# A change to a kernel

A Trainium2 kernel in raw Bass. Each change is traced through the code before it is run; then its result is given, and at the end why.

## The inputs

From the reference program:

~~~python
D_MODEL = 1024
BATCH = 1
SEQ = 256
DEPTH = 1
DEC_BATCH = 8
DEC_SEQ = 4
PAST_LEN = 2048
PAGE_SIZE = 128
POOL_WINDOWS = (2, 4, 8, 16)
POOL_GROUPS = len(POOL_WINDOWS)
POOL_GROUP_DIM = 128
POOL_DIM = POOL_GROUPS * POOL_GROUP_DIM
POOL_BUF = max(POOL_WINDOWS) - 1
N_HEADS = 8
HEAD_DK = 128
HEAD_DV = 128
QK_DIM = N_HEADS * HEAD_DK
V_DIM = N_HEADS * HEAD_DV
CONV_WIDTH = 4
CONV_DIM = 2 * QK_DIM + V_DIM
DELTA_CHUNK = 64
N_GROUPS = 4
EXPERTS_PER_GROUP = 8
N_EXPERTS = N_GROUPS * EXPERTS_PER_GROUP
TOP_K = 2
D_EXPERT = 256
IN_DIM = POOL_DIM + CONV_DIM + 2 * N_HEADS + V_DIM + 2 * D_MODEL
SPLITS = [int(s) for s in np.cumsum([POOL_DIM, CONV_DIM, N_HEADS, N_HEADS, V_DIM, D_MODEL])]
EPS = 1e-6
kernel_name = 'hybrid_pool_gdn_hmoe_step'
_drawn_inputs = setup_inputs
def setup_inputs(seed: int = 0) -> dict:
    key = jax.random.key(seed)
    ks = jax.random.split(key, 28)
    f32 = jnp.float32
    L = DEPTH
    def nrm(k, shape, scale):
        return jax.random.normal(k, shape, f32) * scale
    dt = jax.random.uniform(ks[11], (L, N_HEADS), f32, 0.001, 0.1)
    return {
        'x_prompt': nrm(ks[0], (BATCH, SEQ, D_MODEL), 1.0),
        'x_sample': nrm(ks[1], (DEC_BATCH, DEC_SEQ, D_MODEL), 1.0),
        'cache_pool': nrm(ks[2], (L, DEC_BATCH, POOL_BUF, POOL_DIM), 1.0),
        'cache_conv': nrm(ks[3], (L, DEC_BATCH, CONV_WIDTH - 1, CONV_DIM), 1.0),
        'state_delta': nrm(ks[4], (L, DEC_BATCH, N_HEADS, HEAD_DK, HEAD_DV), 0.3),
        'norm1_w': 1.0 + nrm(ks[5], (L, D_MODEL), 0.02),
        'w_in': nrm(ks[6], (L, D_MODEL, IN_DIM), D_MODEL ** -0.5),
        'w_pool': nrm(ks[7], (L, POOL_GROUPS, POOL_GROUP_DIM, POOL_GROUP_DIM), POOL_GROUP_DIM ** -0.5),
        'pool_scale': 1.0 + nrm(ks[8], (L, POOL_DIM), 0.1),
        'w_conv': nrm(ks[9], (L, CONV_WIDTH, CONV_DIM), CONV_WIDTH ** -0.5),
        'a_log': jnp.log(jax.random.uniform(ks[10], (L, N_HEADS), f32, 1.0, 16.0)),
        'dt_bias': jnp.log(jnp.expm1(dt)),
        'o_norm_w': 1.0 + nrm(ks[12], (L, HEAD_DV), 0.02),
        'w_branch_pool': nrm(ks[13], (L, POOL_DIM, D_MODEL), POOL_DIM ** -0.5),
        'w_branch_delta': nrm(ks[14], (L, V_DIM, D_MODEL), V_DIM ** -0.5),
        'w_out': nrm(ks[15], (L, D_MODEL, D_MODEL), D_MODEL ** -0.5),
        'norm2_w': 1.0 + nrm(ks[16], (L, D_MODEL), 0.02),
        'w_router_group': nrm(ks[17], (L, D_MODEL, N_GROUPS), D_MODEL ** -0.5),
        'b_router_group': nrm(ks[18], (L, N_GROUPS), 0.01),
        'w_router_expert': nrm(ks[19], (L, D_MODEL, N_GROUPS, EXPERTS_PER_GROUP), D_MODEL ** -0.5),
        'b_router_expert': nrm(ks[20], (L, N_GROUPS, EXPERTS_PER_GROUP), 0.01),
        'w_gate': nrm(ks[21], (L, N_EXPERTS, D_MODEL, D_EXPERT), D_MODEL ** -0.5),
        'w_up': nrm(ks[22], (L, N_EXPERTS, D_MODEL, D_EXPERT), D_MODEL ** -0.5),
        'w_down': nrm(ks[23], (L, N_EXPERTS, D_EXPERT, D_MODEL), D_EXPERT ** -0.5),
        'final_norm_w': 1.0 + nrm(ks[24], (D_MODEL,), 0.02),
    }
def setup_inputs(seed=0):
    import zlib
    import numpy as np
    out = dict(_drawn_inputs(seed))
    spreads = {}
    factors = {'b_router_expert': 5.374, 'final_norm_w': 2.856}
    for name, (base, spread) in spreads.items():
        noise = np.random.default_rng([zlib.crc32(name.encode()), seed]).standard_normal(out[name].shape)
        drawn = base * np.exp(spread * noise) if base else spread * noise
        out[name] = __import__('jax').numpy.asarray(drawn.astype(out[name].dtype))
    for name, factor in factors.items():
        out[name] = (out[name] * factor).astype(out[name].dtype)
    return out
~~~

## The kernel

This version passes the check below. Parts that the changes do not touch are left out, as marked.

~~~python
from contextlib import ExitStack
import concourse.bass as bass
from concourse import mybir
F32 = mybir.dt.float32
I32 = mybir.dt.int32
U32 = mybir.dt.uint32
ALU = mybir.AluOpType
ACT = mybir.ActivationFunctionType
AX = mybir.AxisListType
P = 128
D = 1024
KD = D // P
TP = 256
BD, TD = 8, 4
TS = BD * TD
T = TP + TS
TILES = [P, P, TS]
NT = len(TILES)
H = 8
DK = 128
NG = 4
PBUF = 15
CW = 4
NQKV = 3 * H
POOL_C, QKV_C = 0, NG * P
AB_C = QKV_C + NQKV * P
Z_C = AB_C + 2 * H
GATE_C = Z_C + H * P
NE, NGR, EPG = 32, 4, 8
FE = 256
QE = 4
CAP = P // QE
# ... lines 33 to 39 stand in the diff
EPS = 1e-6
SLOT = 8 * 256
RA = 6
PROJ = ([QKV_C + P * c for c in range(NQKV)] + [POOL_C + P * g for g in range(NG)]
        + [Z_C + P * h for h in range(H)] + [GATE_C + P * m for m in range(2 * KD)])
N_V, N_POOL, N_Z, N_GATE, N_PROJ = 2 * H, NQKV, NQKV + NG, NQKV + NG + H, len(PROJ)
IN_ITEMS = N_PROJ // 2
BP_ITEMS, BD_ITEMS, WO_ITEMS = 2, 4, 4
A_ITEMS = IN_ITEMS + BP_ITEMS + BD_ITEMS + WO_ITEMS
QKV_FAST, Z_FAST = range(1, NQKV // 2), range(N_Z // 2, N_GATE // 2)
FAST = (*QKV_FAST, *Z_FAST)
SQUARES_AT = (2, 4, 7, 8)
HT, HK = T // 2, KD // 2
P1, P6, P5, P7, P2, P3, P4 = range(1, 8)
SUM2, SUM4, SUM7, SUM5, SUM6 = range(1, 6)
SLOT_OF = [i % 4 if i < Z_FAST.stop else (2, 3, 0, 1, 4, 5)[i % RA] if i < Z_FAST.stop + RA else i % RA for i in range(A_ITEMS)]
def loads_in(s, upto=A_ITEMS):
    return sum(1 for i in range(upto) if SLOT_OF[i] == s)
def sums_slot(i):
# ... lines 59 to 76 left out
TILE, HALF = 32, P // 2
# ... lines 78 to 99 left out
ORDER = (2, 0, 1)
LOGIT_BANK, RANK_BANK = {2: 6, 0: 7, 1: 6}, {2: 6, 0: 7, 1: 7}
PIECES = [(0, 0), (1, 0), (0, 1), (1, 1), (2, None)]
NY = len(PIECES)
LAST_PIECES = [(t, c) for half in range(2) for c in (2 * half, 2 * half + 1) for t in range(2)] + [(2, None)]
LAST_BACK = (0, 1, 4, 7)
PEEL = 2
FIRST_TURNS, TURN = 1 + NT + 2 * NT, 2 * NT + 1 + NT
def hybrid_step(nc, x_prompt, x_sample, cache_pool, cache_conv, state_delta, norm1_w, w_in, w_pool,
# ... lines 109 to 124 left out
    with ExitStack() as ctx:
# ... lines 126 to 130 left out
        arena = sb("arena", [P, ARENA])
# ... lines 132 to 141 left out
        X = low.take(2 * H * P)
# ... lines 143 to 151 left out
        St = X[:, 2 * 4 * P:2 * H * P].rearrange("p (h v) -> p h v", h=H)
# ... lines 153 to 170 left out
        at = T * 9 + 4 * 32
# ... lines 172 to 197 left out
        ident, ones, triU = [arena[:, kept_at + P * i:kept_at + P * i + P] for i in range(3)]
# ... lines 199 to 214 left out
        zb = X.rearrange("p (g r n) -> p g r n", g=SET, r=2)
# ... lines 216 to 220 left out
        Xc, Yt = by_tile(X[:, 0:2 * H * TILE], TILE), by_tile(X[:, 6 * H * TILE:8 * H * TILE], TILE)
        half = by_tile(X[:, 2 * H * TILE:6 * H * TILE], HALF)
# ... lines 223 to 226 left out
        sc = sb("sc", [P, 768])
        scat = [0]
        def scal(*dims):
# ... lines 230 to 232 left out
            v = sc[:, scat[0]:scat[0] + n]
            scat[0] += n
            assert scat[0] <= 768
            if len(dims) == 2:
                v = v.rearrange("p (a b) -> p a b", a=dims[0])
            return v
        ss1, rs1 = scal(NT), scal(NT)
        ab = scal(NT, 2 * H)
        beta, g_ = scal(NT, H), scal(NT, H)
        t1, t2, t3, t4 = scal(NT, H), scal(NT, H), scal(NT, H), scal(NT, H)
        Gc, Gl = scal(NT, H), scal(NT, H)
        rqk = scal(NT, 2 * H)
        rq, rk = rqk[:, :, 0:H], rqk[:, :, H:2 * H]
        brk, nber, kds, eGl = scal(NT, H), scal(NT, H), scal(NT, H), scal(NT, H)
        nGc = scal(NT, H)
        eGd = scal(H, BD)
        NQ = 7
        qsrc, q4 = scal(NQ * H).rearrange("p (n h) -> p n h", n=NQ), scal(NQ * 2).rearrange("p (n j) -> p n j", n=NQ)
# ... lines 251 to 256 stand in the diff
        U4 = sb("U4", [TS, TS])
        B4 = sb("B4", [TS, TS])
        S4 = sb("S4", [TS, TS])
        qk_at = base_b + KD * T
        b = Cut(qk_at)
        x2 = b.take(2 * D).rearrange("p (n d) -> p n d", n=2)
        x2s = b.take(D // 4)
        slots.append(b.take(SLOT))
        n2_room = b.take(SLOT)
        n2b, n2bs = n2_room[:, 0:D], n2_room[:, D:D + D // 4]
        assert b.at <= qk_at + NQKV * T
        slots.extend(b.take(SLOT) for _ in range(3))
        G = b.take(NT * P).rearrange("p (n s) -> p n s", n=NT)
        back = b.take(T)
        assert b.at <= work0 and len(slots) == N_SLOTS
        x2p = b.take(2 * D).rearrange("p (n k q) -> p n k q", n=2, k=KD)
        x2d = b.take(D // 4).rearrange("p (k q) -> p k q", k=KD)
        h2T = b.take(KD * T).rearrange("p (k t) -> p k t", k=KD)
        xgT_room = b.take(KD * P)
        xgT = xgT_room.rearrange("p (k t) -> p k t", k=KD)
        actT = b.take(FE).rearrange("p (c t) -> p c t", c=2)
        assert b.at <= b_end, (b.at, b_end)
        slots.append(h2T.rearrange("p k t -> p (k t)")[:, 0:SLOT])
        slots.append(b.take(SLOT))
        slots.append(n2_room)
        slots.append(arena[:, base_b:base_b + SLOT])
        slots.append(b.take(SLOT))
        assert b.at <= kept_at, (b.at, kept_at)
        sg = arena[:, base_b + SLOT:base_b + SLOT + FE]
        assert base_b + SLOT + FE <= qk_at
        act_ = h2T.rearrange("p k t -> p (k t)")[:, SLOT:SLOT + FE]
        fnb, fnbs = slots[SPARES[1]][:, 0:D], slots[SPARES[1]][:, D:D + D // 4]
        fn_row = slots[SPARES[2]][0:1, 0:D]
        wr_room = sb("wr", [P, KD * RW])
        wr = wr_room[:, :].rearrange("p (k n) -> p k n", k=KD)
        rb_ = sb("rb_", [P, RW])
        late_room = sb("late_room", [P, NT * 264 + 3 * P])
        r = late_room[:, 0:NT * 264].rearrange("p (t n) -> p t n", t=NT)
        mi = sb("mi", [P, NT, 16], U32)
        e0 = sb("e0", [P, NE])
        over = sb("over", [P, ROUNDS])
        more_i = sb("more_i", [P, 1], I32)
        strU, column_no, same_tok = [late_room[:, NT * 264 + P * i:NT * 264 + P * i + P] for i in range(3)]
        Gw = [late_room[:, P * i:P * i + P] for i in (4, 5)] + [wr_room[:, 0:P]]
        second = [wr_room[:, P:2 * P], strU, triU]
        dn_home = (late_room[:, 0:D // 2], sc[:, 256:256 + D // 2])
        def dn(at, n):
            half = at * 2 // D
            return dn_home[half][:, at - D // 2 * half:at - D // 2 * half + n]
        kept = sb("kept", [P, 3 * 2 * NT])
        w12, cf, cc = [kept[:, 2 * NT * i:2 * NT * i + 2 * NT].rearrange("p (t k) -> p t k", t=NT) for i in range(3)]
        place = sb("place", [P, 1])
        homes = [Sd[:, 0], Sd[:, 1], rows_d, rbd_room, late_room[:, 0:BD * P]] + [stage[:, BD * P * i:BD * P * i + BD * P] for i in range(3)]
        state = [v if i < 2 else (v.rearrange("p r h i -> p (r h i)") if i == 2 else v).rearrange("p (b v) -> p b v", b=BD)
                 for i, v in enumerate(homes)]
        rcat = [0]
        def rcut(*dims):
            n = 1
            for d in dims:
                n *= d
            v = r[:, :, rcat[0]:rcat[0] + n]
            rcat[0] += n
            assert rcat[0] <= r.shape[2]
            return v.rearrange("p t (a b) -> p t a b", a=dims[0]) if len(dims) == 2 else v
        lg, mxg, mxe, pen = rcut(RW), rcut(8), rcut(8), rcut(NGR)
# ... lines 322 to 328 stand in the diff
        tail_mid = sb_small[:, 5:7]
        def last_place(t, c):
            return x2s if t == 2 else x2[:, t, 256 * c:256 * c + 256]
        class Sems(dict):
            def __missing__(self, n):
                self[n] = sem(n)
                return self[n]
        S = Sems()
        ring_in = [sem(f"ring_in{i}") for i in range(N_SLOTS + 1)] + [S["x_in1"], S["x_in2"], sem("ring_in_base"), S["sd_out"]]
        def item_read(i):
            if i < IN_ITEMS:
                return S["proj"], product(i, P4) if i in FAST else chunk(2 * i + 1)
            i -= IN_ITEMS
            if i < BP_ITEMS:
                return S["bp_pe"], 4 * (i + 1)
            i -= BP_ITEMS
            if i < BD_ITEMS:
                return S["bd_pe"], delta_product(i, P4)
            return S["wo_pe"], len(WO_STEPS)
# ... lines 348 to 354 left out
        def added(i, k):
            return NT + len((SUM2, SUM4, SUM7, SUM5, SUM6)) * FAST.index(i) + k
        def weights_summed(i, k):
            return 1 + 4 * FAST.index(i) + k
# ... lines 359 to 393 left out
        def _(sp):
# ... lines 395 to 399 left out
            def diagonal_blocks():
# ... lines 401 to 413 left out
                sp.dma_start(X[:, 0:2 * H * TILE], x_image).then_inc(S["diag"], 16)
# ... lines 415 to 449 left out
            for i in range(A_ITEMS):
# ... lines 451 to 480 left out
                if i == RA + 13:
                    sp.wait_ge(S["memsets"], 1)
                    sp.dma_start(x_image, X[:, 0:2 * H * TILE]).then_inc(S["diag"], 16)
# ... lines 484 to 493 left out
                if i in STORE_AT:
                    store_states(STORE_AT.index(i))
# ... lines 496 to 527 left out
            part_load(1, w_up, QE + 1, SPARES[1])
            sp.wait_ge(S["bd_dve"], KD + 1)
            part_load(1, w_down, QE, EARLY_DOWN)
            for e, s in enumerate(ODD_GATES):
                sp.wait_ge(S["wo_pe"], WO_STEPS.index((1, WO_SLOTS.index(s))) + 1)
                part_load(1, w_gate, QE + e, s)
            part_load(1, w_up, QE + 3, SPARES[3])
            sp.wait_ge(S["xp_pool"], len(WO_STEPS))
            part_load(1, w_up, QE + 2, SPARES[2])
            sp.wait_ge(S["lgt"], NT)
            part_load(1, w_up, QE, SPARES[0])
            def pair_loads(i, ahead):
                first, then = (i % (QUADS // 2)) * (2 * QE), (ahead % (QUADS // 2)) * (2 * QE)
                gates(2 * i + 2, then, 0)
                if isinstance(i, int) and i == 0:
                    downs(1, first + QE)
                    ups(2, then)
                    gates(3, then + QE, 1)
                else:
                    ups(2 * i + 1, first + QE)
                    downs(2 * i + 1, first + QE)
                    gates(2 * i + 3, then + QE, 1)
# ... lines 550 to 556 left out
            last = ((end - 1) % (QUADS // 2)) * (2 * QE) + QE
# ... lines 558 to 573 left out
        def _(pool):
            chain = [0]
            def link(ins):
                chain[0] += 1
                ins.then_inc(S["pool_chain"], 1)
                pool.wait_ge(S["pool_chain"], chain[0])
            def fill(view, parts, pattern, base, mult, op, keep=1.0, other=0.0):
                link(nc.gpsimd.memset(view, keep))
                link(nc.gpsimd.affine_select(out=view, in_=view, compare_op=op, fill=other, base=base,
                                             pattern=pattern, channel_multiplier=mult))
            link(nc.gpsimd.memset(ident, 1.0))
            link(nc.gpsimd.memset(ones, 1.0))
            nc.gpsimd.affine_select(out=ident, in_=ident, compare_op=ALU.is_equal, fill=0.0, base=0,
                                    pattern=[[1, P]], channel_multiplier=-1).then_inc(S["masks"], 1)
            fill(triU, P, [[1, P]], 0, -1, ALU.is_ge)
            fill(above, P, [[1, P]], 0, -1, ALU.is_ge, 0.0, NEVER)
            for u in (U4, B4, S4):
                link(nc.gpsimd.memset(u[:, :], 1.0))
                v = u[:, :].rearrange("p (b t) -> p b t", t=TD)
                link(nc.gpsimd.affine_select(out=v, in_=v, compare_op=ALU.is_ge, fill=0.0, base=0,
                                             pattern=[[-TD, BD], [0, TD]], channel_multiplier=1))
                link(nc.gpsimd.affine_select(out=v, in_=v, compare_op=ALU.is_ge, fill=0.0, base=TD - 1,
                                             pattern=[[TD, BD], [0, TD]], channel_multiplier=-1))
            for u, b0 in ((U4, 0), (S4, -1)):
                link(nc.gpsimd.affine_select(out=u[:, :], in_=u[:, :], compare_op=ALU.is_ge, fill=0.0, base=b0,
                                             pattern=[[1, TS]], channel_multiplier=-1))
            link(nc.gpsimd.memset(lower, 1.0))
            link(nc.gpsimd.memset(lower[:, TILE // 2:TILE], 0.0))
            for q in range(7, 0, -1):
                v = lower[:, 0:TILE // 2]
                link(nc.gpsimd.affine_select(out=v, in_=v, compare_op=ALU.is_ge, fill=float(q % 2 == 0), base=-16 * q,
                                             pattern=[[0, TILE // 2]], channel_multiplier=1))
            link(nc.gpsimd.memset(bmask, 1.0))
            link(nc.gpsimd.affine_select(out=bmask, in_=bmask, compare_op=ALU.is_ge, fill=0.0, base=0,
                                         pattern=[[-TD, BD]], channel_multiplier=1))
            link(nc.gpsimd.affine_select(out=bmask, in_=bmask, compare_op=ALU.is_ge, fill=0.0, base=TD - 1,
                                         pattern=[[TD, BD]], channel_multiplier=-1))
            link(nc.gpsimd.memset(one_of_32, 0.0))
            link(nc.gpsimd.affine_select(out=one_of_32, in_=one_of_32, compare_op=ALU.not_equal, fill=1.0, base=0,
                                         pattern=[[1, 4], [-1, 32]], channel_multiplier=0))
            link(nc.gpsimd.memset(eye4, 0.0))
            for q in range(P // TS):
                link(nc.gpsimd.affine_select(out=eye4, in_=eye4, compare_op=ALU.not_equal, fill=1.0, base=-TS * q,
                                             pattern=[[-1, TS]], channel_multiplier=1))
            link(nc.gpsimd.iota(invc, pattern=[[1, 16]], base=1, channel_multiplier=0,
                                allow_small_or_imprecise_dtypes=True))
            link(nc.gpsimd.iota(e0[:, :], pattern=[[1, NE]], base=0, channel_multiplier=0,
                                allow_small_or_imprecise_dtypes=True))
            link(nc.gpsimd.iota(over[:, :], pattern=[[CAP, ROUNDS]], base=0, channel_multiplier=0,
                                allow_small_or_imprecise_dtypes=True))
            nc.gpsimd.iota(place[:, :], pattern=[[1, 1]], base=0, channel_multiplier=1,
                           allow_small_or_imprecise_dtypes=True).then_inc(S["masks"], 1)
# ... lines 626 to 633 left out
            def sum_weights(i):
# ... lines 635 to 638 left out
                before = [j for j in FAST if j < i and sums_slot(j) == sums_slot(i)]
                if before:
                    pool.wait_ge(S["proj"], product(before[-1], P4))
# ... lines 642 to 685 left out
            nc.gpsimd.memset(X, 0.0).then_inc(S["memsets"], 1)
# ... lines 687 to 690 left out
            nc.gpsimd.affine_select(out=xd, in_=xd, compare_op=ALU.not_equal, fill=1.0, base=0,
                                    pattern=[[1, 16], [-1, 16]], channel_multiplier=0).then_inc(S["memsets"], 1)
# ... lines 693 to 720 left out
            nc.gpsimd.memset(X[:, 2 * H * TILE:6 * H * TILE], 0.0).then_inc(S["memsets"], 1)
            pool.wait_ge(S["sub_done"], 1)
            for h in range(H):
                nc.gpsimd.tensor_tensor(state[h], state[h], eGd[:, h, :].unsqueeze(2).to_broadcast([P, BD, P]),
                                        ALU.mult).then_inc(S["sd_mul"], 1)
            def sum_delta_weights(j):
                item = IN_ITEMS + BP_ITEMS + j
                w = slots[SLOT_OF[item]].rearrange("p (k n) -> p k n", k=KD)
                a11, a12, a21, a22 = w[:, 0:HK, 0:P], w[:, HK:KD, 0:P], w[:, 0:HK, P:2 * P], w[:, HK:KD, P:2 * P]
                s1, s2, s3, s4 = [delta_sums(j)[:, i] for i in range(4)]
                pool.wait_ge(ring_in[SLOT_OF[item]], 16 * loads_in(SLOT_OF[item], item + 1))
                if j >= 2:
                    pool.wait_ge(S["bd_pe"], delta_product(j - 2, P4))
                nc.gpsimd.tensor_tensor(s1, a21, a22, ALU.add).then_inc(S["cols"], 1)
                pool.wait_ge(S["cols"], delta_summed(j, 1))
                nc.gpsimd.tensor_tensor(s2, s1, a11, ALU.subtract).then_inc(S["cols"], 1)
                nc.gpsimd.tensor_tensor(s3, a11, a21, ALU.subtract).then_inc(S["cols"], 1)
                pool.wait_ge(S["cols"], delta_summed(j, 2))
                nc.gpsimd.tensor_tensor(s4, a12, s2, ALU.subtract).then_inc(S["cols"], 1)
            pool.wait_ge(S["y_pe"], 3)
            pool.wait_ge(S["merge"], N_MERGE)
            sum_delta_weights(0)
# ... lines 743 to 748 stand in the diff
                link(nc.gpsimd.affine_select(out=same_tok[:, :], in_=same_tok[:, :], compare_op=ALU.not_equal, fill=1.0,
                                             base=shift, pattern=[[-1, P]], channel_multiplier=1))
            pool.wait_ge(S["misc_in"], 16 * 5)
            link(nc.gpsimd.memset(wr[:, :, NGR:8], 0.0))
            nc.gpsimd.memset(rb_[:, NGR:8], LOW).then_inc(S["cols"], 1)
            for j in range(1, BD_ITEMS):
                sum_delta_weights(j)
            pool.wait_ge(S["y_done"], N_Y)
            pool.wait_ge(S["nb_in"], 16 * 5)
            for n, (t, j) in enumerate(WO_STEPS):
                pool.wait_ge(S["wo_dve"], n + 1)
                if t == 2:
                    nc.gpsimd.tensor_tensor(x2d, x2s.rearrange("p (q k) -> p k q", k=KD), n2bs.rearrange("p (q k) -> p k q", k=KD),
                                            ALU.mult).then_inc(S["xp_pool"], 1)
                else:
                    cols = slice(256 * j, 256 * j + 256)
                    nc.gpsimd.tensor_tensor(x2p[:, t, :, TS * j:TS * j + TS], x2[:, t, cols].rearrange("p (q k) -> p k q", k=KD),
                                            n2b[:, cols].rearrange("p (q k) -> p k q", k=KD), ALU.mult).then_inc(S["xp_pool"], 1)
# ... lines 767 to 772 left out
        def _(act):
            chain = [0]
            def link(ins):
                chain[0] += 1
                ins.then_inc(S["act_chain"], 1)
                act.wait_ge(S["act_chain"], chain[0])
# ... lines 779 to 788 left out
            def x_root(t):
                act.wait_ge(S["sums"], ORDER.index(t) + 1)
# ... lines 791 to 1019 left out
            def step_square(n):
# ... lines 1021 to 1023 left out
                nc.scalar.activation(xgT_room[:, 256 * (n % 4):256 * (n % 4) + 256], src, ACT.Square,
# ... lines 1025 to 1034 left out
            def root(t):
                act.wait_ge(S["z_dve"], 2 * ORDER.index(t) + 1)
                nc.scalar.activation(rs1[:, t:t + 1], rs1[:, t:t + 1], ACT.Sqrt).then_inc(S["z_root"], 1)
            def scale_rows(t):
                act.wait_ge(S["z_dve"], 2 * ORDER.index(t) + 2)
# ... lines 1040 to 1135 left out
            before = end * (2 * NY) - NY
            def square(to, src, room, added):
                act.wait_ge(S["m_yadd"], before + added)
# ... lines 1139 to 1146 left out
            for t in range(2):
                square(lead[:, t:t + 1], x2[:, t, 0:512], xgT_room[:, 512 * t:512 * t + 512], 3 + t)
            act.wait_ge(S["m_dn1"], end * 2 + 1)
            nc.scalar.activation(dn(768, 256), ps[3][:, 0:256], ACT.Copy).then_inc(S["m_dnA"], 1)
            for j in range(4, 8):
                t, c = LAST_PIECES[j]
                act.wait_ge(S["wo_sq"], len(WO_STEPS) + 2)
                square((tail_mid if c == 2 else tail_sq)[:, t:t + 1], last_place(t, c),
                       xgT_room[:, 256 * (j - 4):256 * (j - 4) + 256], j + 1)
# ... lines 1156 to 1167 left out
        def _(pe):
# ... lines 1169 to 1172 left out
            def warm(n):
                for _ in range(n):
                    last = mm(ps[5][:, T:T + P], ones, ident, start=True, stop=True)
# ... lines 1176 to 1181 left out
            def scale_rows_out(t):
                m = TILES[t]
                pe.wait_ge(S["xn"], ORDER.index(t) + 2)
                mm(ps[t][:, T:T + m], ones[0:m, :], rs_diag[0:m, t, 0:m], start=True, stop=True).then_inc(S["x_t"], 1)
# ... lines 1186 to 1210 left out
            def block_product(to, left, right, first=True):
                for k in range(HK):
                    last = mm(to[:, 0:HT], left[:, k, :], right[:, k, :], start=(first and k == 0), stop=(k == HK - 1),
                              skip_group_check=True)
# ... lines 1215 to 1289 left out
            def decay_sums():
                bank = ps[7][:, T:T + 192]
                pe.wait_ge(S["g_done"], 1)
                for t in range(2):
                    mm(bank[:, 64 + 8 * t:72 + 8 * t], triU, g_[:, t], start=False, stop=True, skip_group_check=True)
                    mm(bank[:, 96 + 8 * t:104 + 8 * t], ones, g_[:, t], start=False, stop=True, skip_group_check=True)
                mm(bank[0:TS, 80:88], U4[:, :], g_[0:TS, 2], start=False, stop=True, skip_group_check=True)
                mm(bank[0:TS, 112:120], B4[:, :], g_[0:TS, 2], start=False, stop=True, skip_group_check=True)
                mm(bank[:, 128:192], ones[0:TS, :], gbd[0:TS].rearrange("p h b -> p (h b)"),
                   start=False, stop=True, skip_group_check=True).then_inc(S["pe_G"], 1)
            def nothing():
                pass
            for i in QKV_FAST:
# ... lines 1303 to 1310 left out
                if i in SQUARES_AT:
                    squares(SQUARES_AT.index(i))
# ... lines 1313 to 1360 left out
            def sample_rows():
                pe.wait_ge(S["decrb"], 3)
                pe.wait_ge(S["wp_ev"], NG)
                for g, own in enumerate(QUAD):
                    mm(ps[7][own, 0:6 * TS], ones[0:TS, 0:TS], rbd[:, g].rearrange("p r j i -> p (r j i)"), start=True, stop=True)
# ... lines 1366 to 1583 left out
            early, late = range(NG // 2), range(NG // 2, NG)
# ... lines 1585 to 1589 left out
            branch_pool(0, late)
# ... lines 1591 to 1595 left out
            branch_pool(1, late)
# ... lines 1597 to 1611 left out
            branch_pool(4, late)
# ... lines 1613 to 1618 left out
            def delta_block(bank, left, right, first=True):
                for k in range(HK):
                    last = mm(bank[:, 0:HT], left[:, k, :], right[:, k, :], start=(first and k == 0), stop=(k == HK - 1),
                              skip_group_check=True)
# ... lines 1623 to 1653 left out
            def wo_half(n, ks):
                t, j = WO_STEPS[n]
                bank = ps[4 + n % 2]
                for k in ks:
                    if n == 0:
                        pe.wait_ge(S["bd_dve"], k + 1)
                    if t == 2:
                        for q in range(WO_ITEMS):
                            w = slots[SLOT_OF[A_ITEMS - WO_ITEMS + q]].rearrange("p (k n) -> p k n", k=KD)
                            last = mm(bank[TS * q:TS * q + TS, 0:256], merged[:, k, TP:T], w[:, k, :],
                                      start=(k == 0), stop=(k == KD - 1))
                    else:
                        w = slots[SLOT_OF[A_ITEMS - WO_ITEMS + j]].rearrange("p (k n) -> p k n", k=KD)
                        last = mm(bank[:, 0:256], merged[:, k, P * t:P * t + P], w[:, k, :],
# ... lines 1668 to 1677 left out
                last.then_inc(S["h2_t"], 1)
            def step_logits(n):
                t, j = WO_STEPS[n]
                if n <= LAST_STEP - 1:
                    pe.wait_ge(S["h2_ev"], n + 1)
                else:
                    pe.wait_ge(S["h2_last"], 1)
                if n == 0:
                    pe.wait_ge(S["bd_dve"], KD + 1)
                chunks = range(KD) if t == 2 else (2 * j, 2 * j + 1)
                for k in chunks:
                    for own in ([slice(TS * g, TS * g + TS) for g in range(4)] if t == 2 else [slice(0, P)]):
                        last = mm(ps[LOGIT_BANK[t]][own, 0:RW], h2T[:, k, P * t:P * t + TILES[t]], wr[:, k, :],
                                  start=(k == 0), stop=(k == KD - 1))
                if chunks[-1] == KD - 1:
                    last.then_inc(S["lgt"], 1)
            def step_rank(t, earlier, own):
                bank = ps[RANK_BANK[t]]
                before = ORDER[:ORDER.index(t)]
# ... lines 1697 to 1709 stand in the diff
                    to = ps[k // 4][:, P * (k % 4):P * (k % 4) + P]
                    if t == 2:
                        for g in range(4):
                            own = slice(TS * g, TS * g + TS)
                            ins = mm(to[own, :], x2d[own, k, :], G[own, 2, :],
                                     start=(first and k % 4 == 0), stop=(last_tile and k % 4 == 3), skip_group_check=True)
                    else:
                        ins = mm(to, x2p[:, t, k, :], G[:, t, :],
                                 start=(first and k % 4 == 0), stop=(last_tile and k % 4 == 3), skip_group_check=True)
                    if last_tile and k % 4 == 3:
                        ins.then_inc(S[f"m_g{k // 4}"], 1)
            def sample_squares(n):
                if n == 1:
                    pe.wait_ge(S["wo_sq"], 1)
                else:
                    pe.wait_ge(S["wo_sq"], len(WO_STEPS) + len(LAST_PIECES) - 2)
                mm(ps[7][:, 0:1], same_tok[:, :], oss[:, 2, 0:1] if n == 1 else tail_sq[:, 2:3],
                   start=True, stop=True).then_inc(S["ssq_pe"], 1)
            for n in range(len(WO_STEPS)):
# ... lines 1729 to 1742 left out
                if n == 6:
                    pe.wait_ge(S["seating"], 2)
# ... lines 1745 to 1751 left out
            pe.wait_ge(S["seating"], 4)
# ... lines 1753 to 1764 left out
            def rank_totals():
                for s in ORDER:
                    m = TILES[s]
                    last = mm(ps[6][:, 0:NE], ones[0:m, :], picks[0:m, s, :], start=(s == ORDER[0]), stop=(s == ORDER[-1]))
# ... lines 1769 to 1772 left out
            def loaded(table, i, u):
                n = i + 1 if table in (EVEN_GATES, ODD_GATES) else 2 * i + u + 1
                for s in table:
                    base = loads_in(s) if s < RA else 0
# ... lines 1777 to 1782 left out
                    if (s in UPS or s == DOWNS[0]) and not (isinstance(n, int) and n == 1):
                        base -= 1
                    pe.wait_ge(ring_in[s], (n + base) * 16)
            def products(i, u, table, to):
                w = [slots[s].rearrange("p (k n) -> p k n", k=KD) for s in table]
                for k in range(KD):
                    if table in (EVEN_GATES, ODD_GATES) and k == 4:
                        pe.wait_ge(S["m_xg1"], 2 * i + u + 1)
                    for e in range(QE):
                        last = mm(to[CAP * e:CAP * e + CAP, 0:FE], xgT[:, k, CAP * e:CAP * e + CAP], w[e][:, k, :],
# ... lines 1793 to 1816 left out
            def final_weights():
                pe.wait_ge(S["nb_in"], 16 * 6)
                pe.wait_ge(S["m_sg"], 2 * PEEL)
                for c in range(2):
                    for at in (0, 256):
                        last = mm(ps[c][:, at:at + 256], ones[0:1, :], fn_row[:, 512 * c + at:512 * c + at + 256],
                                  start=True, stop=True)
                    last.then_inc(S["lgt"], 1)
                for g in range(4):
                    last = mm(ps[2][TS * g:TS * g + TS, FE:2 * FE], ones[0:1, 0:TS], fn_row[:, 256 * g:256 * g + 256],
# ... lines 1827 to 1834 left out
            def down_half(u, table, half):
                for c in range(2):
                    for e in range(QE):
                        w = slots[table[e]].rearrange("p (c n) -> p c n", c=2)
                        last = mm(ps[5 + half][CAP * e:CAP * e + CAP, :], actT[:, c, CAP * e:CAP * e + CAP],
                                  w[:, c, 512 * half:512 * half + 512], start=(c == 0), stop=(c == 1))
                last.then_inc(S[f"m_dn{half}"], 1)
            def way_back(q, u, pieces):
                for j in pieces:
                    t, half = PIECES[j]
                    bank = ps[4 if (NY * u + j) % 2 else 7]
# ... lines 1846 to 1851 left out
                    if t == 2:
                        for g in range(4):
                            last = mm(bank[TS * g:TS * g + TS, 0:256], back[:, TP:T], dn(256 * g, 256),
                                      start=True, stop=True)
                    else:
                        last = mm(bank[:, :], back[:, P * t:P * t + P], dn(512 * half, 512),
                                  start=True, stop=True)
                    last.then_inc(S["m_y"], 1)
            def last_down(half, part, c):
                bank = ps[((5, 2), (6, 3))[half][part]]
                at = 512 * half + 256 * part
                for e in range(QE):
                    w = slots[LAST_DOWNS[e]].rearrange("p (c n) -> p c n", c=2)
                    last = mm(bank[CAP * e:CAP * e + CAP, 0:256], actT[:, c, CAP * e:CAP * e + CAP],
                              w[:, c, at:at + 256], start=(c == 0), stop=(c == 1))
                return last
            def last_back(q, pieces):
                for j in pieces:
                    t, c = LAST_PIECES[j]
                    bank = ps[LAST_BACK[j % 4]]
                    if j >= 4:
                        pe.wait_ge(S["m_yadd"], (q + 1) * NY + (j - 3))
                    if t == 2:
                        for g in range(4):
                            last = mm(bank[TS * g:TS * g + TS, 0:256], back[:, TP:T], dn(256 * g, 256),
                                      start=True, stop=True)
                    else:
                        last = mm(bank[:, 0:256], back[:, P * t:P * t + P], dn(256 * c, 256),
# ... lines 1880 to 1910 left out
            def last_pair(i):
# ... lines 1912 to 1931 left out
                pe.wait_ge(S["last_in0"], 16 * QE)
# ... lines 1933 to 1937 left out
                pe.wait_ge(S["last_in1"], 16 * QE)
# ... lines 1939 to 1945 left out
                pe.wait_ge(S["ab_in"], 16 * (3 + QE))
# ... lines 1947 to 1964 left out
        def _(dve):
            V = nc.vector
            chain = [0]
            def link(ins):
                chain[0] += 1
                ins.then_inc(S["dve_chain"], 1)
                dve.wait_ge(S["dve_chain"], chain[0])
            def last_as(ins, s, v):
                ins.then_inc(S[s], 1)
                dve.wait_ge(S[s], v)
            def spread(v, m, n):
                return v.unsqueeze(2).to_broadcast([m, v.shape[1], n])
            last_as(V.memset(sc[:, :], 1.0), "xn", 1)
            def x_mean(t):
                m = TILES[t]
                dve.wait_ge(S["sq_sum"], ORDER.index(t) + 1)
                V.tensor_scalar(rs1[0:m, t:t + 1], ss1[0:m, t:t + 1], 1.0 / D, EPS, ALU.mult, ALU.add).then_inc(S["sums"], 1)
            def x_scale(t):
                m = TILES[t]
                dve.wait_ge(S["root_tap"], ORDER.index(t) + 1)
                link(V.reciprocal(rs1[0:m, t:t + 1], rs1[0:m, t:t + 1]))
                V.tensor_scalar(rs_diag[0:m, t, 0:m], ident[0:m, 0:m], rs1[0:m, t:t + 1], None, ALU.mult).then_inc(S["xn"], 1)
            def x_scale_rows(t):
                dve.wait_ge(S["x_t"], ORDER.index(t) + 1)
# ... lines 1989 to 1999 left out
            last_as(V.tensor_copy(smallT[:, 0:117], ps[7][:, T:T + 117]), "small_ev", 1)
# ... lines 2001 to 2020 left out
            def conv(n, first, last=CW - 1):
# ... lines 2022 to 2024 left out
                for j in range(first, last + 1):
                    ins = V.scalar_tensor_tensor(c, e[:, j:j + NACC], smallT[:, NQKV * j + n:NQKV * j + n + 1], c,
# ... lines 2027 to 2031 left out
            def later_tokens(n, src, bank):
                e = E[n % 3]
                dve.wait_ge(S["raw_cp"], n - 2)
                V.tensor_tensor(e[:, CW - 1 + HT:CE], src[:, 0:TP - HT], bank[:, 0:TP - HT], ALU.add)
                return V.tensor_tensor(e[:, CE:EW].rearrange("p (b r) -> p b r", b=BD)[:, :, CW - 1:],
                                       src[:, TP - HT:HT].rearrange("p (b t) -> p b t", b=BD),
                                       bank[:, TP - HT:HT].rearrange("p (b t) -> p b t", b=BD), ALU.add)
# ... lines 2039 to 2048 left out
            def add_u7(i):
                u4, bank = pair_parts(i)[:, 2], pair_banks(i)[1]
                dve.wait_ge(S["proj"], product(i, P7))
                dve.wait_ge(S["sums"], added(i, SUM4))
                if i in Z_FAST:
                    ins = V.tensor_tensor(zT[:, 2 * i + 1 - N_Z, HT:T], u4, bank[:, 0:HT], ALU.add)
                else:
                    ins = later_tokens(2 * i + 1, u4, bank)
                ins.then_inc(S["sums"], 1)
            def add_u5(i):
                u2, bank = pair_parts(i)[:, 1], pair_banks(i)[0]
                dve.wait_ge(S["proj"], product(i, P3))
                if i in Z_FAST:
                    ins = V.tensor_tensor(zT[:, 2 * i - N_Z, HT:T], u2, bank[:, 0:HT], ALU.add)
                else:
                    ins = later_tokens(2 * i, u2, bank)
                ins.then_inc(S["sums"], 1)
            def add_u6(i):
                u2, bank = pair_parts(i)[:, 1], pair_banks(i)[1]
                to = zT[:, 2 * i + 1 - N_Z, 0:HT] if i in Z_FAST else E[(2 * i + 1) % 3][:, CW - 1:CW - 1 + HT]
                dve.wait_ge(S["proj"], product(i, P4))
                V.tensor_tensor(to, u2, bank[:, 0:HT], ALU.add).then_inc(S["sums"], 1)
# ... lines 2071 to 2107 left out
            def decays_in():
                bank = ps[7][:, T:T + 192]
                dve.wait_ge(S["pe_G"], 1)
                dve.wait_ge(S["g_done"], 1)
                for t, m in enumerate(TILES):
                    link(V.tensor_copy(Gc[0:m, t, :], bank[0:m, 64 + 8 * t:72 + 8 * t]))
                    link(V.tensor_copy(Gl[0:m, t, :], bank[0:m, 96 + 8 * t:104 + 8 * t]))
            def decays_end():
                bank = ps[7][:, T:T + 192]
                link(V.tensor_copy(eGd, bank[:, 128:192].rearrange("p (h b) -> p h b", h=H)))
# ... lines 2118 to 2121 left out
            def squares_by_token():
                dve.wait_ge(S["ssd"], 5)
                for t, m in enumerate(TILES):
# ... lines 2125 to 2127 left out
                    link(V.tensor_scalar(q, by_head[:, 0:2, :], float(DK), EPS * DK, ALU.mult, ALU.add))
# ... lines 2129 to 2187 left out
            def window(g):
# ... lines 2189 to 2203 left out
                last_as(V.scalar_tensor_tensor(pooled[:, g, TP:T].rearrange("p (b t) -> p b t", b=BD), new(src), 1.0 / w,
# ... lines 2205 to 2224 left out
            def prep(h):
# ... lines 2226 to 2230 left out
                for c in range(2):
                    for j, (to, by) in enumerate(((aqT, Dt[:, P * c:P * c + P]), (AT, AT[:, 2 * h + c, :]))):
                        ins = V.scalar_tensor_tensor(to[:, 2 * h + c, :], products[:, TP * c + P * j:TP * c + P * j + P],
# ... lines 2234 to 2268 left out
            def sample_values():
# ... lines 2270 to 2274 left out
                last_as(V.tensor_copy(vnq, quads(ps[7][:, 0:2 * P])), "decdve", 8)
# ... lines 2276 to 2326 left out
            for i in range(1, 16):
# ... lines 2328 to 2330 left out
                ins = V.tensor_reduce(xd[:, i, 0:i], pr, AX.X, ALU.add)
# ... lines 2332 to 2335 left out
            def tiles_flipped():
                dve.wait_ge(S["diag"], 16 * 19)
                V.transpose(XTc.rearrange("p g c -> p (g c)"), X[:, 0:2 * H * TILE]).then_inc(S["xt_ev"], 1)
# ... lines 2339 to 2373 left out
            def scan_r(n):
# ... lines 2375 to 2378 left out
                ins = V.tensor_tensor(by_head(R4), by_head(ps[2][:, :]), spread(beta[:, c, own], P, P), ALU.mult)
                if c == 1:
                    link(ins)
                    dve.wait_ge(S["ks_pe"], hg + 1)
                    for i in range(SET):
                        at = slice(P * i, P * i + P)
                        ins = V.scalar_tensor_tensor(R4[:, at], ps[0][:, at], nber[:, c, SET * hg + i:SET * hg + i + 1], R4[:, at],
# ... lines 2386 to 2393 left out
            def scan_s(n):
# ... lines 2395 to 2398 left out
                else:
                    for i in range(SET):
                        h = SET * hg + i
                        ins = V.scalar_tensor_tensor(St[:, h, :], St[:, h, :], eGl[:, 1, h:h + 1], ps[6][:, P * i:P * i + P],
# ... lines 2403 to 2519 left out
                V.scalar_tensor_tensor(v, ps[4 + n % 2][:, 0:256], 0.5, v, ALU.mult, ALU.add).then_inc(S["wo_dve"], 1)
            def row_scale(t):
# ... lines 2522 to 2528 left out
                dve.wait_ge(S["z_root"], ORDER.index(t) + 1)
                V.reciprocal(rs1[:, t:t + 1], rs1[:, t:t + 1]).then_inc(S["z_dve"], 1)
                dve.wait_ge(S["z_dve"], 2 * ORDER.index(t) + 2)
            def lead_sum(t):
                dve.wait_ge(S["wo_sq"], 4 * t + 4)
                link(V.tensor_reduce(lead[:, t:t + 1], oss[:, t, 0:WO_ITEMS - 1], AX.X, ALU.add))
                link(V.tensor_scalar(lead[:, t:t + 1], lead[:, t:t + 1], D * EPS, None, ALU.add))
            def pick(t):
                dve.wait_ge(S["lgt"], ORDER.index(t) + 1)
                link(V.scalar_tensor_tensor(lg[:, t, :], ps[LOGIT_BANK[t]][:, 0:RW], rs1[:, t:t + 1], rb_[:, :],
                                            ALU.mult, ALU.add))
                link(V.max(mxg[:, t, :], lg[:, t, 0:8]))
                link(V.max_index(mi[:, t, 0:8], mxg[:, t, :], lg[:, t, 0:8]))
                link(V.tensor_scalar(pen[:, t, :], e0[:, 0:NGR], mi[:, t, 0:1], LOW, ALU.not_equal, ALU.mult))
                le = lg[:, t, 8:RW].rearrange("p (g e) -> p g e", g=NGR)
                link(V.tensor_tensor(le, le, spread(pen[:, t, :], P, EPG), ALU.add))
                link(V.max(mxe[:, t, :], lg[:, t, 8:RW]))
                link(V.max_index(mi[:, t, 8:16], mxe[:, t, :], lg[:, t, 8:RW]))
                link(V.tensor_tensor(oh[:, t], e0[:, :].unsqueeze(1).to_broadcast([P, 2, NE]), spread(mi[:, t, 8:10], P, NE),
                                     ALU.is_equal))
                V.tensor_tensor(picks[:, t, :], oh[:, t, 0, :], oh[:, t, 1, :], ALU.add).then_inc(S["seating"], 1)
            def seat(t):
# ... lines 2551 to 2564 stand in the diff
                    row_scale(2)
                if n == 2:
                    pick(2)
                if n == 4:
                    seat(2).then_inc(S["m_G"], 1)
                    lead_sum(0)
                if n == 5:
                    row_scale(0)
                    pick(0)
                if n == 6:
                    seat(0).then_inc(S["m_G"], 1)
                if n == 7:
                    lead_sum(1)
            dve.wait_ge(S["h2_t"], len(WO_STEPS))
            V.tensor_copy(h2T[:, KD - 2:KD, P:2 * P], ps[2 + LAST_STEP % 2][:, 0:256].rearrange("p (c t) -> p c t", c=2)).then_inc(S["h2_last"], 1)
            row_scale(1)
            pick(1)
            seat(1).then_inc(S["m_G"], 1)
            V.tensor_tensor(eg4, lg[:, :, 0:NGR], mxg[:, :, 0:1].to_broadcast([P, NT, NGR]), ALU.subtract).then_inc(S["rt_d"], 1)
            V.tensor_tensor(ed, mxe[:, :, 1:2], mxe[:, :, 0:1], ALU.subtract).then_inc(S["rt_d"], 1)
            def wait_from(s, v):
                if not isinstance(v, int) or v >= 1:
                    dve.wait_ge(s, v)
            def rows_in(q):
                dve.wait_ge(S["m_g0"], q + 1)
# ... lines 2590 to 2595 stand in the diff
            link(V.scalar_tensor_tensor(cf, rnd, float(NE * CAP - CAP), spot, ALU.mult, ALU.add))
            dve.wait_ge(S["rt_e"], 2)
            link(V.tensor_reduce(pg, eg4, AX.X, ALU.add))
            link(V.tensor_scalar(w12[:, :, 1:2], ed, 1.0, None, ALU.add))
            link(V.tensor_tensor(w12[:, :, 0:1], w12[:, :, 1:2], pg, ALU.mult))
            link(V.reciprocal(w12[:, :, 0:1], w12[:, :, 0:1]))
            V.tensor_tensor(w12[:, :, 1:2], w12[:, :, 0:1], ed, ALU.mult).then_inc(S["rt_d"], 1)
            dve.wait_ge(S["ranked"], NT + 1)
            link(V.tensor_reduce(cnt, ps[6][:, 0:NE], AX.X, ALU.max))
            link(V.tensor_tensor(itc, cnt.to_broadcast([P, ROUNDS]), over[:, :], ALU.is_gt))
            link(V.tensor_reduce(itf, itc, AX.X, ALU.add))
            V.tensor_scalar(more_i[:, :], itf, float(QUADS // 2), -float(QUADS // 2), ALU.mult, ALU.add).then_inc(S["route"], 1)
            def seats_of_next(src, turns):
                V.tensor_scalar(cc, src, float(P), None, ALU.subtract).then_inc(S["turns"], 1)
                dve.wait_ge(S["turns"], turns + 1)
                for t in ORDER:
                    V.tensor_scalar(G[:, t, :], column_no[:, :], cc[:, t, 0:1], None, ALU.is_equal).then_inc(S["turns"], 1)
                dve.wait_ge(S["turns"], turns + (1 + NT))
                for t in ORDER:
                    ins = V.scalar_tensor_tensor(G[:, t, :], column_no[:, :], cc[:, t, 1:2], G[:, t, :], ALU.is_equal, ALU.add)
                ins.then_inc(S["m_G"], 1)
            def seat_weights(src, turns):
                for t in ORDER:
                    m = TILES[t]
                    for k, to in ((0, Gw[t][0:m, :]), (1, second[t][0:m, :])):
                        V.tensor_scalar(to, column_no[0:m, :], src[0:m, t, k:k + 1], w12[0:m, t, k:k + 1], ALU.is_equal,
                                        ALU.mult).then_inc(S["turns"], 1)
                dve.wait_ge(S["turns"], turns + 2 * NT)
                for t in ORDER:
                    m = TILES[t]
                    ins = V.tensor_tensor(Gw[t][0:m, :], Gw[t][0:m, :], second[t][0:m, :], ALU.add)
# ... lines 2627 to 2637 left out
            def add_pieces(q, u, pieces):
                for j in pieces:
                    t, half = PIECES[j]
                    bank = ps[4 if (NY * u + j) % 2 else 7]
                    dve.wait_ge(S["m_y"], q * NY + (j + 1))
                    v = x2s if t == 2 else x2[:, t, 512 * half:512 * half + 512]
                    V.tensor_tensor(v, v, bank[:, 0:v.shape[1]], ALU.add).then_inc(S["m_yadd"], 1)
# ... lines 2645 to 2738 left out
~~~

## The check

Each version is built for the chip and then run in the instruction-level simulator with its race detector on. The run must end, and the outputs must be finite and agree with the reference within bounds. A version can fail by a data race, a semaphore race, a deadlock, NaN or inf, wrong values, a read of memory that it has not written, or a refusal by the build. The simulator fills memory that was never written with NaN and refuses most reads of bytes that still belong to an earlier tile. The race detector takes semaphore waits and drains, with what follows from them, as order. Queue order serves between TensorE's matmuls and transposes, except in the row-tile case below; on another engine it does not order a compute instruction's write after an earlier compute instruction's read, whatever the distance. It also counts as data races, when nothing orders them, two engines on one PSUM bank and 32-partition quadrant, reads included; two matmuls from different row tiles of one tiling mode into one bank and quadrant; and two Pool instructions in which different Q7 cores both read or both write the same 16 partitions, the cores being counted from each operand's start partition. A wait on an engine's compute instruction covers its earlier compute instructions. Most reads of SBUF or PSUM bytes last written under another tensor's name are refused, padding included.

## Change 1, to the kernel above

~~~diff
--- before.py
+++ after.py
@@ -33,7 +33,7 @@
 ROUNDS = -(-T // CAP)
 QUADS = NE // QE
 MORE_MAX = (ROUNDS - 1) * QUADS // 2
-FAR = 1.0e6
+STEP = 1024
 NEVER = -1.0e30
 LOW = -3.0e38
 RW = 8 + NE
@@ -251,6 +251,7 @@
         Gc4, rk4, rq4, beta4, nber4, kds4, qs4 = [q4[:, i, :] for i in range(NQ)]
         oss, orr = scal(NT, H), scal(NT, H)
         gbd = scal(H, BD)
+        seat_code, expert_code = sc[:, 604:604 + P], sc[:, 604 + P:604 + P + NE]
         sb_small = sb("sb_small", [P, 64])
         dtb, alog = sb_small[:, 8:8 + H], sb_small[:, 16:16 + H]
         bmask, invc = sb_small[:, 24:24 + BD], sb_small[:, 32:48]
@@ -322,7 +323,7 @@
         oh, prode = rcut(2, NE), rcut(2, NE)
         picks = rcut(NE)
         eg4, ed, pg = rcut(NGR), rcut(1), rcut(1)
-        rank, spot, late, near, rnd = rcut(2), rcut(2), rcut(2), rcut(2), rcut(2)
+        code, rank, spot, rnd = rcut(2), rcut(2), rcut(2), rcut(2)
         full = rcut(2, ROUNDS - 1)
         cnt, itf, itc = sb_small[:, 1:2], sb_small[:, 2:3], sb_small[:, 48:48 + ROUNDS]
         lead, tail_sq = sb_small[:, 3:5], sb_small[:, 57:61]
@@ -743,6 +744,10 @@
             pool.wait_ge(S["sd_out"], 16 * H)
             fill(strU[:, :], P, [[1, P]], -1, -1, ALU.is_ge)
             link(nc.gpsimd.iota(column_no[:, :], pattern=[[1, P]], base=0, channel_multiplier=0,
+                                allow_small_or_imprecise_dtypes=True))
+            link(nc.gpsimd.iota(seat_code.rearrange("p (e c) -> p e c", e=QE), pattern=[[STEP, QE], [1, CAP]], base=0,
+                                channel_multiplier=0, allow_small_or_imprecise_dtypes=True))
+            link(nc.gpsimd.iota(expert_code, pattern=[[STEP // P, NE]], base=0, channel_multiplier=0,
                                 allow_small_or_imprecise_dtypes=True))
             link(nc.gpsimd.memset(same_tok[:, :], 0.0))
             for shift in range(-P + TS, P, TS):
@@ -1697,13 +1702,15 @@
                 if own:
                     pe.wait_ge(S["seating"], 2 * ORDER.index(t) + 1)
                 if earlier:
+                    mm(bank[:, 0:NE], ones, expert_code, start=True, stop=False, skip_group_check=True)
                     for s in before:
                         m = TILES[s]
-                        mm(bank[:, 0:NE], ones[0:m, :], picks[0:m, s, :], start=(s == before[0]), stop=False)
+                        mm(bank[:, 0:NE], ones[0:m, :], picks[0:m, s, :], start=False, stop=False, skip_group_check=True)
                 if own:
                     m = TILES[t]
                     for at in range(0, P, m):
-                        last = mm(bank[at:at + m, 0:NE], strU[0:m, 0:m], picks[0:m, t, :], start=(not before), stop=True)
+                        last = mm(bank[at:at + m, 0:NE], strU[0:m, 0:m], picks[0:m, t, :], start=False, stop=True,
+                                  skip_group_check=True)
                     last.then_inc(S["ranked"], 1)
             def gathers(t, first=False, last_tile=False):
                 for k in range(KD):
@@ -2551,14 +2558,9 @@
                 dve.wait_ge(S["ranked"], ORDER.index(t) + 1)
                 link(V.tensor_tensor(prode[:, t], oh[:, t], ps[RANK_BANK[t]][:, 0:NE].unsqueeze(1).to_broadcast([P, 2, NE]),
                                      ALU.mult))
-                last_as(V.tensor_reduce(rank[:, t, :], prode[:, t], AX.X, ALU.add), "seating", 2 * ORDER.index(t) + 2)
-                link(V.scalar_tensor_tensor(spot[:, t, :], mi[:, t, 8:10], float(CAP), rank[:, t, :], ALU.mult, ALU.add))
-                link(V.tensor_scalar(late[:, t, :], rank[:, t, :], float(CAP), FAR, ALU.is_ge, ALU.mult))
-                link(V.tensor_tensor(near[:, t, :], spot[:, t, :], late[:, t, :], ALU.add))
-                return seat_rows(t, near)
-            def seat_rows(t, seats):
-                link(V.tensor_scalar(G[:, t, :], column_no[:, :], seats[:, t, 0:1], None, ALU.is_equal))
-                return V.scalar_tensor_tensor(G[:, t, :], column_no[:, :], seats[:, t, 1:2], G[:, t, :], ALU.is_equal, ALU.add)
+                last_as(V.tensor_reduce(code[:, t, :], prode[:, t], AX.X, ALU.add), "seating", 2 * ORDER.index(t) + 2)
+                link(V.tensor_scalar(G[:, t, :], seat_code, code[:, t, 0:1], None, ALU.is_equal))
+                return V.scalar_tensor_tensor(G[:, t, :], seat_code, code[:, t, 1:2], G[:, t, :], ALU.is_equal, ALU.add)
             for n in range(len(WO_STEPS)):
                 step_evac(n)
                 if n == 1:
@@ -2590,6 +2592,8 @@
                 wait_from(S["m_up"], q)
                 V.tensor_copy(xgT[:, 0:4, :].rearrange("p k t -> p (k t)"), ps[0][:, :]).then_inc(S["m_xg0"], 1)
             rows_in(0)
+            link(V.scalar_tensor_tensor(rank, mi[:, :, 8:10], -float(STEP), code, ALU.mult, ALU.add))
+            link(V.scalar_tensor_tensor(spot, mi[:, :, 8:10], float(CAP), rank, ALU.mult, ALU.add))
             link(V.tensor_tensor(full, rank.unsqueeze(3).to_broadcast([P, NT, 2, ROUNDS - 1]),
                                  over[:, 1:].unsqueeze(1).unsqueeze(1).to_broadcast([P, NT, 2, ROUNDS - 1]), ALU.is_ge))
             link(V.tensor_reduce(rnd, full, AX.X, ALU.add))
~~~

### Trace

1. Hunks in order.
 - `FAR` goes and `STEP = 1024` comes.
 - `seat_code` = `sc[:, 604:732]` and `expert_code` = `sc[:, 732:764]`, cut by hand.
 - `code, rank, spot, rnd` replace `rank, spot, late, near, rnd` in `r`.
 - Pool: two linked iotas fill the new views.
 - PE `step_rank`: a matmul of `ones` by `expert_code` opens the bank; the `picks` matmuls become `start=False`. Banks 6 and 7.
 - DVE `seat`: `code` is reduced and compared with `seat_code`; `late`, `near`, `seat_rows` go.
 - DVE after `rows_in(0)`: `rank` and `spot` computed for all tiles.

2. Where does column 604 fall? NT=3, H=8. Running sum of `scal`: ss1, rs1 6; ab 54; beta, g_ 102; t1..t4 198; Gc, Gl 246; rqk 294; brk..eGl 390; nGc 414; eGd 478; qsrc 534; q4 548; oss, orr 596; gbd 660. So 604:660 overlaps `gbd` (596:660), 660:764 was uncut, and `oss`/`orr` (548:596) are untouched. The end, 764, is under 768.

3. Is `gbd` dead when Pool writes? Its printed reader is `mm(bank[:, 128:192], ones[0:TS, :], gbd[0:TS]...)` in `decay_sums`, early on PE. Before the iotas Pool waits `pool.wait_ge(S["y_pe"], 3)`, a PE increment far after `decay_sums`. A wait on an engine's compute instruction covers its earlier compute instructions, so the read is done. The writer of `gbd` came before that read through `g_done`. The whole-`sc` memset (`"xn", 1`) precedes all of these. No later use of `gbd` is printed.

4. The other overlap is `dn_home`, whose second half is `sc[:, 256:768]`, covering both new views. Does ACT write it while they are still read? `dn` holds down products, which need `actT`, then `xgT`, then the gathers, and these need G after `seat(t).then_inc(S["m_G"], 1)`. The last `seat_code` read is that very instruction in `seat(1)`. The last `expert_code` read precedes `ranked`, for which `seat` waits. Later rounds use `column_no` in `seats_of_next`, never `seat_code`. So overwriting them is harmless.

5. Who orders the Pool writes before PE and DVE reads? Both iotas go through `link`, stand beside the `column_no` iota, and precede `sum_delta_weights(j)` for j=1..3, which increments `cols`, and the `xp_pool` products. The PE waits for those are in left-out lines, but the delta products multiply these sums and the later gathers read `x2p`; PE reads `strU` from the same Pool stretch in the same `step_rank`. DVE reads `seat_code` after `ranked`, behind PE. The extra links only move `chain[0]`, counted as it goes. On Pool itself each core writes its own partitions from start 0, and each link waits.

6. Values. `seat_code` pattern `[[1024, 4], [1, 32]]` gives 1024e+c, at most 3103. `expert_code` pattern `[[8, 32]]` gives 8e, at most 248. `ones` has 128 rows, so the product is 128·8e = 1024e, at most 31744. Adding a rank of at most a few hundred stays below 1024 per expert and far below 2^24, so the Vector engine's fp32 is exact. `seat_code == code` holds only for e in 0..3 and rank under 32; column 32e+c is the old `near` column. Example: e=2, rank 5 gives 2053, column 69; the old spot was 2·32+5 = 69. Rank 40 with e=0 gives 40, which no column holds, as the old FAR arranged. The masks agree.

7. PSUM accumulation. For t=0: `ones`×`expert_code` with start=True writes columns 0:32 over 128 partitions of bank 7, setting those bits; `picks` of tile 2 adds, then `strU` adds. For t=1: the same, with two earlier tiles. The Trainium skill's PSUM page says a matmul without first_mm adds where the bit is set, so these sums hold. The old first `picks` matmul also carried start=True in the same bank, so no new clear arrives there.

8. Tile 2: `before` is empty. With `earlier` true, the expert matmul opens bank 6 on all four quadrants, then `for at in range(0, P, m)` adds at 0, 32, 64, 96. The logits of tile 2 are in bank 6 too; `pe.wait_ge(S["seating"], 1)` stands before the new matmul when `own` is true, and `pick(2)` increments seating after its reads, so no overwrite of live logits. With `earlier` false, nothing would open the bank and ranks would add onto logits. The calls are in the left-out 1745 to 1751 and 1753 to 1764; their arguments cannot be read. This stays the open risk, and the body's rewrite to `start=False` fits only calls with `earlier` set, or ones whose bank an earlier call has opened.

9. Row tiles: the 128-row expert matmul and the 32-row `strU[0:32, 0:32]` ones go into one bank. They run in one queue, the small ones all on row tile 0 with column tiles 0 to 96; mixed heights (32-row `ones[0:m]` then 128-row) were already used for t=0. `skip_group_check=True` is on every rewritten matmul. The moving operand is fp32 SBUF, 32 columns: legal.

10. `rcut` sum: 60, +128 = 188, picks 220, 226, four pairs 234, full (2·8) 250, under 264. `code` at 226:228 is fully written: each tile's reduce covers 128 partitions, since tile 2 was spread over four quadrants.

11. `rank` = mi·(−1024)+code, shape [P,3,2], uint32 in0 as the old `spot` line had. `last_as(..., "seating", ...)` made DVE wait on every `code` write. `rank` and `spot` are linked before `full` and `cf`. Then cf = spot + 992·rnd, unchanged in value.

12. Do `Gw` writes hit live `r` bytes? `Gw[1]` is `late_room[:, 640:768]`, and r's tile 2 starts at 528, so its 226:234 is 754:762. `code` was last read by the linked `rank`, `rank` by the linked `full`, `spot` by the linked `cf`; each is waited for before seat weights. A source placed in `r` would be clobbered there, which makes a hidden use of `near` by `seat_weights` implausible.

13. Removed links in `seat`: the `spot`, `late`, `near` waits guarded only their own results. The first G write is still linked before the second reads it; `code` is guarded by `seating`, whose count 2·index+2 is unchanged.

14. Weighing: no certain fault appears. The riskiest new access is the opening of bank 6 for tile 2, ordered by `pe.wait_ge(S["seating"], 2 * ORDER.index(t) + 1)`, with the call argument unseen; next are the `sc` overlays, closed by `y_pe` and `m_G`. A pass is expected.

Verdict before the run: it passes the check (chance of passing: 82 in 100).

### Result

The version passed the check.

## Why change 1 passed

A near version failed with a data race:

~~~text
RaceCondition: Single-core race (core 0)
WRITE(arena) without proper synchronization with prior op READ(arena) which is PE instruction #1592, but this WRITE is only synchronized with PE instructions through #1589.
Prior Instruction I-3929 :  PE Matmult wait:S[seating]>=3 out=[dt.float32@ps7_set:[[512, 128], [1, 32]]] in=[dt.float32@arena_set+45312:[[50560, 128], [1, 32]], dt.float32@arena_set+50304:[[50560, 128], [1, 128]]] start_tensor_calc=True stop_tensor_calc=False tile_size=(128, 128) tile_position=(0, 0) 
[cut]
~~~

From that version to this one:

~~~diff
--- before.py
+++ after.py
@@ -252,4 +252,5 @@
         oss, orr = scal(NT, H), scal(NT, H)
         gbd = scal(H, BD)
+        seat_code, expert_code = sc[:, 604:604 + P], sc[:, 604 + P:604 + P + NE]
         sb_small = sb("sb_small", [P, 64])
         dtb, alog = sb_small[:, 8:8 + H], sb_small[:, 16:16 + H]
@@ -275,5 +276,4 @@
         xgT_room = b.take(KD * P)
         xgT = xgT_room.rearrange("p (k t) -> p k t", k=KD)
-        seat_code, expert_code = xgT_room[:, 5 * P:6 * P], xgT_room[:, 5 * P - NE:5 * P]
         actT = b.take(FE).rearrange("p (c t) -> p c t", c=2)
         assert b.at <= b_end, (b.at, b_end)
~~~

The change could most easily have broken over where the two constant tables live until their last reads. `step_rank` reads `expert_code` for every tile, and `seat` reads `seat_code` after that.

The near version put them in `xgT_room[:, 5 * P - NE:6 * P]`, columns 608 to 767. Its message names a PE matmul with `S[seating]>=3`, a `ps7` output, start True and a 32-column input. That is the `ones` by `expert_code` matmul of tile 0 (2·1+1 = 3, `RANK_BANK[0]` = 7). A later arena write was ordered only after PE #1589, and the read is #1592. The writer is cut off; likely it is `step_square`, whose `xgT_room[:, 256 * (n % 4):256 * (n % 4) + 256]` covers 512 to 767 when n % 4 is 2.

The rule, from the message, is that a write needs a semaphore path from another engine's earlier read of the same bytes.

The passing line is `sc[:, 604:604 + P], sc[:, 604 + P:604 + P + NE]`. Columns 604 to 763 overlap the old `gbd` (596 to 659), whose printed reader in `decay_sums` comes long before Pool's `y_pe` wait. They also overlap `dn_home`'s second half, columns 256 to 767. Those products come down the chain from gathers that use G, whose last tile is signalled by `seat(1).then_inc(S["m_G"], 1)`.

On a chip. No chip run of this version is shown, and a pass in the simulator leaves that open.

The trace in hindsight. The forecast was right. Steps 2 to 4 decided it: they sum the `scal` cuts to 660 and close both overlays of columns 604 to 763, by `y_pe` and `m_G`. Step 8 rested on the `step_rank` calls, which are left out; the pass settles for the simulator that bank 6 is opened properly. Step 5 rested on unprinted PE waits for the Pool iotas, and step 12 on an unseen part of `seat_weights`; the run reported no race or wrong value from either. Step 4 also took the PE wait on `m_G` from lines not printed.

To carry over. When new constant tables are overlaid on scratch space, list every later writer of those columns, rotating scratch such as `step_square`'s included, and find the semaphore that orders each one after the tables' last read on every engine.
